# A change to a kernel

A Trainium2 kernel in raw Bass. Each change is traced through the code before it is run; then its result is given, and at the end why.

## The inputs

From the reference program:

~~~python
D_MODEL = 2048
BATCH = 1
SEQ = 256
DEPTH = 2
N_A_LAYERS = DEPTH // 2
N_B_LAYERS = DEPTH - N_A_LAYERS
SSM_WIDTH = D_MODEL // 2
SSM_GROUP = 16
SSM_GROUPS = SSM_WIDTH // SSM_GROUP
SSM_STATE = 64
DT_MIN = 0.001
DT_MAX = 0.1
N_HEADS = 16
HEAD_DIM = 128
N_KV_HEADS = 4
HEADS_PER_KV = N_HEADS // N_KV_HEADS
ATTN_WIDTH = N_HEADS * HEAD_DIM
KV_WIDTH = N_KV_HEADS * HEAD_DIM
N_BRANCH = 3
CMP_BLOCK = 32
CMP_STRIDE = 16
SEL_BLOCK = 64
N_SELECT = 16
WINDOW = 512
Q_BLOCK = 64
B_IN_WIDTH = ATTN_WIDTH * (1 + N_BRANCH) + N_BRANCH * N_HEADS
LN_EPS = 1e-5
DEEPNORM_ALPHA = (2 * DEPTH) ** 0.25
DEEPNORM_BETA = (8 * DEPTH) ** -0.25
MASK_VALUE = -1e30
FORCE_SCORE = 1e6
DEPTH_2 = 1
EPS = 1e-6
CHUNK = 64
A_HEADS = 8
A_DK = 128
A_DV = 128
A_WIDTH = A_HEADS * A_DV
B_QK_HEADS = 4
B_V_HEADS = 8
B_DK = 128
B_DV = 128
B_WIDTH = B_V_HEADS * B_DV
CONV = 4
B_CONV_CH = 2 * B_QK_HEADS * B_DK + B_WIDTH
MIX_WIDTH = A_WIDTH + B_WIDTH
P_HEADS = 8
N_KEYS = 128
P_DKEY = 256
def setup_inputs(seed=0):
    out = dict(first_inputs(seed))
    for name, value in second_inputs(seed + 1).items():
        if name != "x":
            out[name + "_2"] = value
    return out
def setup_inputs(seed=0):
    import zlib
    import numpy as np
    out = dict(_drawn_inputs(seed))
    spreads = {}
    factors = {'a_lam_re': 64.0,
     'a_lam_im': 29.016,
     'a_log_dt': 31.488,
     'a_b_re': 34.808,
     'a_b_im': 36.864,
     'a_c_re': 34.184,
     'a_c_im': 34.304,
     'a_b_glu': 61.037,
     'cmp_pos_k': 64.0,
     'cmp_pos_v': 8.0,
     'hgrn_norm_g_2': 57.886,
     'gdn_norm_g_2': 58.392,
     'final_norm_g_2': 24.596,
     'ffn_norm_g_2': 19.873}
    for name, (base, spread) in spreads.items():
        noise = np.random.default_rng([zlib.crc32(name.encode()), seed]).standard_normal(out[name].shape)
        drawn = base * np.exp(spread * noise) if base else spread * noise
        out[name] = jnp.asarray(drawn.astype(out[name].dtype))
    for name, factor in factors.items():
        out[name] = (out[name] * factor).astype(out[name].dtype)
    return out
~~~

## The kernel

This version passes the check below. Parts that the changes do not touch are left out, as marked.

~~~python
import itertools
from contextlib import ExitStack
import numpy as np
import concourse.bass as bass
from concourse import mybir
F32 = mybir.dt.float32
F32R = mybir.dt.float32r
BF16 = mybir.dt.bfloat16
U32 = mybir.dt.uint32
ALU = mybir.AluOpType
ACT = mybir.ActivationFunctionType
AX = mybir.AxisListType
P = 128
T = 256
TT = T // P
D = 2048
KC = D // P
PIECES = 4
# ... lines 19 to 21 left out
BANKS = 3
BANK = 512
# ... lines 24 to 29 left out
SCALE = float(HD) ** -0.5
NEG = -1e30
LN_EPS = 1e-5
ALPHA = 4.0 ** 0.25
EPS = 1e-6
AH = 8
CH = 32
NCH = P // CH
BVH, BQH = 8, 4
PH, NKEY, TOPK = 8, 128, 16
N_A_IN, N_GLU, N_A_OUT, N_KV, N_B_IN, N_B_OUT, N_IN2, N_OUT2, N_WQ = 8, 2, 4, 12, 32, 8, 28, 8, 8
# ... lines 41 to 76 left out
        self.eng, self.own, self.n = eng, own, {}
    def __call__(self, ins, sem=None):
        sem = self.own if sem is None else sem
# ... lines 80 to 86 left out
        self.mem = ctx.enter_context(nc.sbuf_tensor("mem", [P, MEM], F32))
        self.rounded = ctx.enter_context(nc.sbuf_tensor("rounded", [P, ROUNDED], F32R))
        self.ps = ctx.enter_context(nc.psum_tensor("ps", [P, 8, BANK], F32))
# ... lines 90 to 92 left out
        self.multiplied = self.sem("multiplied")
        self.bank_free = self.sem("bank_free")
# ... lines 95 to 102 left out
    def sem(self, name):
        handle = self.nc.alloc_semaphore(name)
        self.part.append(handle)
        return handle
# ... lines 107 to 112 left out
    def at(self, off, n):
        assert WORK0 + off + n <= MEM, (off, n)
        return self.mem[:, WORK0 + off:WORK0 + off + n]
    def split_x(self, low, at=0, n=KC * T):
        return self.rounded[:, X_HIGH + at:X_HIGH + at + n], self.at(low, n // 2).bitcast(BF16)
    def split_small(self, low, n, at=0):
# ... lines 119 to 130 left out
    def stream(self, sp, upto, ahead=True):
        upto = min(PIECES * upto + (RAW if ahead else 0), PIECES * AT_EXPERTS + RAW)
# ... lines 133 to 173 left out
        for n, (i, half, kk) in enumerate(KINDS[part % 2]):
# ... lines 175 to 203 left out
    def split_and_drain(self, eng, first, n, split, emit=None):
# ... lines 205 to 217 left out
    def transposes(self, src, dst, upto, head=None):
        nc, ps = self.nc, self.ps
        self.phase += 1
        full, copied = self.sem(f"turned_{self.phase}"), self.sem(f"turned_out_{self.phase}")
# ... lines 222 to 251 left out
        def head(block):
            rows, var, root, normed = (self.sem(f"{n}_{self.phase}") for n in
                                       ("ln_rows", "ln_var", "ln_root", "ln_done"))
            @block.scalar
            def _(act):
                act.dma_start(g, self.ins["ln_g"][layer]).then_inc(rows, 16)
                act.dma_start(b, self.ins["ln_b"][layer]).then_inc(rows, 16)
                act.wait_ge(var, 1)
                nc.scalar.activation(st[:, 56:58], st[:, 52:54], ACT.Sqrt).then_inc(root, 1)
            @block.vector
            def _(dve):
                v = self.stepper(dve, self.vstep)
                for tt in range(TT):
                    for c in range(4):
                        v(nc.vector.bn_stats(st[:, 24 * tt + 6 * c:24 * tt + 6 * c + 6],
                                             x[:, tt * D + c * 512:tt * D + c * 512 + 512]))
                    v(nc.vector.bn_aggr(st[:, 48 + 2 * tt:50 + 2 * tt], st[:, 24 * tt:24 * tt + 24]))
                nc.vector.tensor_scalar(st[:, 52:54], st[:, 49:52:2], LN_EPS, None, ALU.add).then_inc(var, 1)
                dve.wait_ge(root, 1)
                v(nc.vector.reciprocal(st[:, 58:60], st[:, 56:58]))
                dve.wait_ge(rows, 32)
                for tt in range(TT):
                    xs = x[:, tt * D:(tt + 1) * D]
                    v(nc.vector.tensor_scalar(xs, xs, st[:, 48 + 2 * tt:49 + 2 * tt], st[:, 58 + tt:59 + tt],
                                              ALU.subtract, ALU.mult))
                    v(nc.vector.tensor_tensor(xs, xs, g, ALU.mult))
                    v(nc.vector.tensor_tensor(out[:, tt * D:(tt + 1) * D], xs, b, ALU.add), normed)
            return [(normed, TT)]
# ... lines 280 to 287 left out
        rows, sums, msq, root = (self.sem(f"{n}_{tag}") for n in ("rms_row", "rms_sums", "rms_mean", "rms_root"))
# ... lines 289 to 310 left out
        nc, ps = self.nc, self.ps
# ... lines 312 to 330 left out
STEP = 4
# ... lines 332 to 335 left out
def s5_mixer_states(k):
    nc, ps, ins = k.nc, k.ps, k.ins
# ... lines 338 to 367 left out
    S_BANK, Y_BANK = (4, 0), (4, 6)
# ... lines 369 to 694 left out
def s5_output(k):
    nc, ps = k.nc, k.ps
    gel, uz, small = k.at(S5_GEL, 2048), k.at(S5_UZ, 4096), k.s5["small"]
    z = uz[:, 2048:]
    sig, yy, sz = k.at(25600, 2048), k.at(27648, 2048), k.at(29696, 2048)
# ... lines 700 to 724 left out
    with nc.Block() as block:
# ... lines 726 to 736 left out
        def _(act):
# ... lines 738 to 742 left out
            for n in range(N_GLU):
# ... lines 744 to 747 left out
                for sub in range(4):
                    j = 4 * n + sub
                    last = nc.scalar.activation(sig[:, j * T:(j + 1) * T],
# ... lines 751 to 759 left out
        def _(dve):
# ... lines 761 to 774 left out
            for n in range(N_A_OUT):
# ... lines 776 to 780 left out
                for tt in range(TT):
                    cols = slice(tt * D + n * 512, tt * D + n * 512 + 512)
                    last = nc.vector.scalar_tensor_tensor(out=dst[:, cols], in0=x[:, cols], scalar=ALPHA,
# ... lines 784 to 792 left out
    nc, ps = k.nc, k.ps
# ... lines 794 to 809 left out
def compress(k):
    nc, ps = k.nc, k.ps
# ... lines 812 to 818 left out
    w_in, pos_sum, pos_out, hid_sum, hid_out, out_sum, c_out = (
        k.sem(n) for n in "cmp_weights pos_sum pos_copied hidden_sum hidden_gelu cmp_sum cmp_copied".split())
    n = KVH * NCMP
    with nc.Block() as block:
# ... lines 823 to 829 left out
        def _(pe):
            pe.wait_ge(w_in, 96)
            for i in range(2):
                src = kv[:, 2 * i * BANK:(2 * i + 2) * BANK].rearrange("p (h t) -> p h t", t=T)
# ... lines 834 to 866 left out
    for tt in range(TT):
# ... lines 868 to 873 left out
def attention_inputs(k):
    nc, ps = k.nc, k.ps
    hT, q, z = k.split_x(H1_LOW), k.at(QT, 4096), k.at(Z, 12288)
    gate, w = k.at(GATE, TT * 48), k.at(W_GATE, KC * 48)
    parts = k.split_small(ATT, KC * 48)
    w_in, w_high, w_low, g_sum = k.sem("gate_weights"), k.sem("gate_w_high"), k.sem("gate_w_low"), k.sem("gate_sum")
    with nc.Block() as block:
# ... lines 881 to 891 left out
        def _(dve):
            k.split_and_drain(dve, AT_B_IN, N_B_IN, k.low)
            dve.wait_ge(w_high, 1)
            nc.vector.tensor_tensor(parts[1], w, parts[0].bitcast(F32), ALU.subtract).then_inc(w_low, 1)
        @block.scalar
        def _(act):
# ... lines 898 to 904 left out
            nc.scalar.activation(gate.rearrange("p (a n) -> p a n", a=TT),
                                 ps[:, 6, 0:TT * 64].rearrange("p (a n) -> p a n", a=TT)[:, :, 0:48],
                                 ACT.Sigmoid).then_inc(g_sum, 1)
            act.wait_ge(g_sum, 2)
def attention(k):
    nc, ps = k.nc, k.ps
    kv, q, z, gate, y = k.at(KV, 6144), k.at(QT, 4096), k.at(Z, 12288), k.at(GATE, TT * 48), k.at(Y, 4096)
    kcT, vc = k.at(KC_T, KVH * NCMP), k.at(VC, KVH * HD)
    o = ATT
    tri = k.at(o, P)
# ... lines 915 to 921 left out
    st = [k.at(o + 3712 + 16 * i, 16) for i in range(2)]
    (masks, c_scores, c_raised, c_exp, c_norm, s_ready, m_ready, e_ready, turned, c_turned, pt_ready, ct_ready, o_ready,
     o_read) = (k.sem("att_" + n) for n in (
# ... lines 925 to 931 left out
        at = (tile + g // 2) * BANK + kb * 256 + (g % 2) * HD
        return kv[:, at:at + HD]
    with nc.Block() as block:
# ... lines 935 to 999 left out
        def _(act):
            def exps(i):
# ... lines 1002 to 1007 left out
                for b in range(2):
                    a(nc.scalar.activation(prob[i % 2][:, b * T:b * T + n], ps[:, i % 2, b * T:b * T + n], ACT.Exp,
                                           bias=st[i % 2][:, 2 + b:3 + b], scale=SCALE,
                                           accum_out=st[i % 2][:, 4 + b:5 + b]), e_ready if b else None)
# ... lines 1012 to 1019 left out
            for tt in range(TT):
                act.wait_ge(c_raised, tt + 1)
                nc.scalar.activation(ce[:, tt * 240:(tt + 1) * 240], ce[:, tt * 240:(tt + 1) * 240], ACT.Exp,
                                     scale=SCALE).then_inc(c_exp, 1)
# ... lines 1024 to 1101 left out
AF, AQ, AI = 8192, 10240, 12288
PRB, QKV, TOK = 14336, 18432, 22528
CM, UM, TM, QM = 14336, 16384, 18432, 20480
NM, AM, QKT = 26624, 28672, 30720
MASKS, GDN_SMALL, BA, W_BETA, BETA_LOW = 32768, 34176, 34752, 34784, 35040
HG_LG, HG_TRI, GAINS, NORM_ST, HG_FAC, SQ = 35168, 35232, 35264, 35520, 35680, 35744
XN_LOW = 36896
KA, EN, ZB, ZA, HB, KTOK, HG_ST, HG_ATT, RESET, QA = (14336, 16384, 18432, 20480, 22528, 24576, 26624, 28672, 30720, 32768)
# ... lines 1110 to 1120 stand in the diff
    normed_x = k.sem("xn_ready")
    xT = k.split_x(XN_LOW)
    k.transposes(k.at(8192, 4096), xT, AT_IN2, lambda block: (
        k.rms_scale(block, k.at(H2, 4096), "attn_norm_g_2", k.at(12288, 2048), k.at(14336, 16), k.at(8192, 4096),
                    "in2", normed_x) or [(normed_x, TT)]))
    first, n_pieces = PIECES * AT_IN2, PIECES * N_IN2
    w, ba, parts = k.at(W_BETA, KC * 16), k.at(BA, 32), k.split_small(BETA_LOW, KC * 16)
    src, qkv, tok, cw = k.at(PRB, 4096), k.at(QKV, 4096), k.at(TOK, 4096), k.at(GDN_SMALL, 64)
# ... lines 1129 to 1137 left out
    mix = k.at(MIX, 4096)
    th = lambda a: a.rearrange("p (t h) -> p t h", t=TT)
    m3 = lambda a: a.rearrange("p (n s) -> p n s", s=P)
    h3 = lambda a: a.rearrange("p (h d) -> p h d", h=BVH)
    half = lambda a, f: a[:, f * 1024:(f + 1) * 1024]
    wide = lambda b: ps[:, b:b + 2, :].rearrange("p b n -> p (b n)")
    tok4 = tok.rearrange("p (t c d) -> p t c d", t=TT, d=P)
    qk4 = tok4[:, :, 0:8, :]
# ... lines 1146 to 1154 stand in the diff
    gains, nst, sq = k.at(GAINS, 256), k.at(NORM_ST, 160), k.at(SQ, 1024)
    z = [k.at(ZA, 2048), k.at(ZB, 2048)]
    mixT = mh, ml = k.split_x(MIX_LOW)
    w_in, w_high, w_low, b_sum, ba_ready, conv_in, masks_in, row_in, lb_in, gains_in = (k.sem("mx_" + n) for n in (
        "beta_weights beta_w_high beta_w_low beta_sum beta_copied conv_weights masks rows lower_bounds gains").split())
    conv, silu, turned, copied = (k.sem("cv_" + n) for n in "convolved silu turned copied".split())
    (beta_done, soft_in, soft_exp, soft_add, soft_ln, a_exp, ss_in, ss_root, normed, qk_turned, qk_copied, gc_in, gc_sum,
     gc_copied, gb_ready, gr_sum, gr_read, d_ready, d_exp, e_ready, v_scaled) = (k.sem("gg_" + n) for n in (
         "beta low exp one_plus log a_exp squares roots normed qk_turned qk_copied g_ready gc_sum gc_copied g_spread "
         "gc_rows rows_read diffs exps small_exp values_scaled").split())
    (kk_sum, n_ready, c_ready, q_sum, q_copied, du_sum, t_done, u_done, first_turned) = (k.sem("gs_" + n) for n in (
        "kk_sum n_ready c_ready q_sum q_copied du_sum t_done u_done c0_turned").split())
    (vn_sum, vn_ready, kd_ready, o_sum, s_sum, s_ready, ks_sum, r_ready, qs_sum, qs_read, o0_out, o1_out) = (
        k.sem("go_" + n) for n in (
            "values_sum values kd_ready out_sum state_sum state ks_sum r_ready qs_sum qs_read out0_copied out1").split())
    (lb_exp, sig, f_ready, logged, centred, exps, scaled, kturned, kt_ready, att_ready, att_masked, ds_ready,
# ... lines 1171 to 1177 stand in the diff
        return "channel" if n < 16 * PIECES else "token"
    with nc.Block() as block:
        @block.sync
        def _(sp):
            sp.dma_start(w, k.ins["w_beta"]).then_inc(w_in, 16)
            sp.dma_start(cw, k.ins["conv_w"]).then_inc(conv_in, 16)
            sp.dma_start(rows, k.ins["gdn_rows"]).then_inc(row_in, 16)
            sp.dma_start(masks[:, 0:4 * P], k.ins["masks2"][:, 0:4 * P]).then_inc(masks_in, 16)
            sp.dma_start(levels, k.ins["masks2"][:, 4 * P + CH:]).then_inc(masks_in, 16)
            sp.dma_start(lg[:, 0:16], k.ins["hgrn_lb"]).then_inc(lb_in, 16)
            sp.dma_start(tri, k.ins["masks2"][:, 4 * P:4 * P + CH]).then_inc(lb_in, 16)
            sp.dma_start(gains, k.ins["head_norms"]).then_inc(gains_in, 16)
            k.stream(sp, AT_OUT2)
        @block.tensor
        def _(pe):
            at = [0]
            def upto(p):
                for n in range(at[0], p):
                    k.piece(pe, first + n, xT, kind(n))
                at[0] = max(at[0], p)
# ... lines 1198 to 1216 left out
            head = lambda a, h: a[:, h * P:(h + 1) * P]
# ... lines 1218 to 1264 left out
            for lv in range(1, NL):
                for f in range(2):
                    p = AT_LEVELS + 4 * (lv - 1) + 2 * f
                    upto(p)
                    pe.wait_ge(u_done, 2 * lv + f)
                    pe.wait_ge(c_ready, 2 * lv + f + 1)
                    for n in range(8):
                        to = f * 1024 + n * P
# ... lines 1273 to 1275 left out
                    pe.wait_ge(q_copied, 2 * (lv - 1) + f + 1)
                    pe.wait_ge(t_done, min(2 * lv + f, 2 * NL - 2))
                    for n in range(8):
                        to = f * 1024 + n * P
                        mm = nc.tensor.matmul(block_of(4, n), tm[:, to:to + P], head(qm[f], n), start=True, stop=True)
                    if lv < NL - 1:
                        for n in range(8):
                            to = f * 1024 + n * P
# ... lines 1284 to 1291 left out
            eight(4, lambda h: head(um, h), lambda h: head(v_of(0), h)).then_inc(vn_sum, 1)
# ... lines 1293 to 1295 left out
            eight(6, lambda h: head(kd, h), lambda h: head(vn, h)).then_inc(s_sum, 1)
            eight(4, lambda h: head(am, h), lambda h: head(vn, h)).then_inc(o_sum, 1)
# ... lines 1298 to 1302 left out
            eight(6, k1, lambda h: head(state, h)).then_inc(ks_sum, 1)
            eight(4, q1, lambda h: head(state, h)).then_inc(qs_sum, 1)
            upto(AT_VALUES1)
            pe.wait_ge(r_ready, 1)
            eight(6, lambda h: head(um, 8 + h), lambda h: head(r, h)).then_inc(vn_sum, 1)
            upto(AT_OUT1)
            pe.wait_ge(vn_ready, 2)
# ... lines 1310 to 1316 stand in the diff
                        to = h * T + tt * P + c * CH
                        mm = nc.tensor.matmul(ps[32 * c:32 * c + 32, 3, tt * 256 + h * CH:tt * 256 + (h + 1) * CH],
                                              ka[:, to:to + CH], qa[:, to:to + CH], start=True, stop=True)
            mm.then_inc(att_ready, 1)
            upto(AT_KTURN)
# ... lines 1322 to 1330 left out
            pe.wait_ge(k.bank_free, drained(19))
            pe.wait_ge(att_masked, TT)
            for cc in range(HG_CH):
                tt, c = divmod(cc, NCH)
                rs = slice(32 * c, 32 * c + 32)
                if cc:
                    pe.wait_ge(hs_ready, cc)
                if cc < HG_CH - 1:
                    for h in range(AH):
                        mm = nc.tensor.matmul(ps[:, 4 + h // 4, (h % 4) * P:(h % 4) * P + P],
# ... lines 1341 to 1366 stand in the diff
                        mm = nc.tensor.transpose(ps[:, b, c * T + tt * P:c * T + tt * P + P],
                                                 mix[:, tt * D + kc * P:tt * D + kc * P + P], k.ident)
                mm.then_inc(full, 1)
        @block.scalar
        def _(act):
            a = k.stepper(act, k.astep)
            at = [0]
            def drain(s):
# ... lines 1375 to 1383 left out
                ins.then_inc(k.bank_free, 1)
            def upto(p):
                for n in range(at[0], min(p + HIGH_AHEAD, n_pieces)):
                    k.high(act, first + n)
                    if n >= PIECES + HIGH_AHEAD and (n - HIGH_AHEAD) % PIECES == 0:
                        drain((n - HIGH_AHEAD) // PIECES - 1)
                at[0] = max(at[0], min(p + HIGH_AHEAD, n_pieces))
            def convolved(s):
                for j in (2 * s, 2 * s + 1):
                    act.wait_ge(conv, j + 1)
                    nc.scalar.activation(qkv[:, j * T:(j + 1) * T], qkv[:, j * T:(j + 1) * T], ACT.Silu).then_inc(silu, 1)
# ... lines 1395 to 1402 left out
            upto(AT_BETA + 1)
            act.wait_ge(b_sum, 1)
            nc.scalar.copy(ba, ps[:, 3, 0:32]).then_inc(ba_ready, 1)
            act.wait_ge(soft_in, 1)
# ... lines 1407 to 1412 stand in the diff
            upto(9)
            convolved(0)
            upto(12)
            act.wait_ge(d_ready, 1)
            a(nc.scalar.activation(nm, nm, ACT.Exp, scale=-1.0), d_exp)
# ... lines 1418 to 1467 left out
            nc.scalar.copy(mix[:, 1024:2048], wide(4)).then_inc(o0_out, 1)
            upto(AT_VALUES1)
            act.wait_ge(vn_sum, 2)
# ... lines 1471 to 1509 stand in the diff
        @block.vector
        def _(dve):
            v = k.stepper(dve, k.vstep)
            tt_, ts_, stt = nc.vector.tensor_tensor, nc.vector.tensor_scalar, nc.vector.scalar_tensor_tensor
            at = [0]
            def upto(p):
                for n in range(at[0], min(p + LOW_AHEAD, n_pieces)):
                    k.low(dve, first + n)
                at[0] = max(at[0], min(p + LOW_AHEAD, n_pieces))
            def convolve(j):
                upto(2 * j + 6 - j % 2)
                dve.wait_ge(k.bank_free, drained(j // 2))
                x, y = src[:, j * T:(j + 1) * T], qkv[:, j * T:(j + 1) * T]
                wj = [cw[:, 4 * j + n:4 * j + n + 1] for n in range(4)]
                v(ts_(y, x, wj[3], None, ALU.mult))
                for n in range(3):
                    s = 3 - n
                    v(stt(out=y[:, s:], in0=x[:, 0:T - s], scalar=wj[n], in1=y[:, s:], op0=ALU.mult, op1=ALU.add),
                      conv if n == 2 else None)
            def level_mask(lv, f):
                mask = levels[:, lv * P:(lv + 1) * P].unsqueeze(1).to_broadcast([P, 8, P])
                v(tt_(m3(half(cm, f)), m3(half(nm, f)), mask, ALU.mult), c_ready)
# ... lines 1532 to 1537 stand in the diff
            dve.wait_ge(ba_ready, 1)
            v(tt_(th(small["x"]), th(ba)[:, :, 8:16], dt, ALU.add))
            v(ts_(small["relu"], small["x"], 0.0, None, ALU.max))
            v(ts_(small["low"], small["x"], -1.0, None, ALU.mult))
            v(tt_(small["low"], small["low"], small["x"], ALU.min), soft_in)
            upto(AT_BETA + 1)
            dve.wait_ge(soft_exp, 1)
# ... lines 1545 to 1550 stand in the diff
            v(tt_(th(small["g"]), th(small["relu"]), small["na"][:, 0:8].unsqueeze(1).to_broadcast([P, TT, 8]), ALU.mult),
              gc_in)
            v(nc.vector.tensor_copy(m3(xt), small["g"].unsqueeze(2).to_broadcast([P, 16, P])), gb_ready)
            dve.wait_ge(conv_in, 16)
            convolve(0)
            convolve(1)
# ... lines 1557 to 1612 left out
            eye = k.ident.unsqueeze(1).to_broadcast([P, 8, P])
            for f in range(2):
                level_mask(0, f)
                upto(30 + f)
            for f in range(2):
                v(tt_(m3(half(tm, f)), eye, m3(half(cm, f)), ALU.subtract), t_done)
# ... lines 1619 to 1634 stand in the diff
            for lv in range(1, NL):
                for f in range(2):
                    i = 2 * (lv - 1) + f
                    upto(AT_LEVELS + 2 * i)
                    dve.wait_ge(du_sum, i + 1)
                    v(tt_(half(um, f), half(um, f), wide(4), ALU.subtract), u_done)
                    if lv < NL - 1:
# ... lines 1642 to 1647 stand in the diff
                        v(tt_(tok4[:, tt, 8:16, :], tok4[:, tt, 8:16, :],
                              small["beta"][:, tt * 8:tt * 8 + 8].unsqueeze(2).to_broadcast([P, 8, P]), ALU.mult),
                          v_scaled)
                    if i == 10:
                        kt = tok[:, 512:1024].rearrange("p (h d) -> p h d", h=BQH).unsqueeze(2).to_broadcast(
                            [P, BQH, 2, P])
                        ek = small["ekd"][:, 0:8].rearrange("p (h r) -> p h r", r=2).unsqueeze(3).to_broadcast(
                            [P, BQH, 2, P])
                        v(tt_(kd.rearrange("p (h r d) -> p h r d", h=BQH, r=2), kt, ek, ALU.mult), kd_ready)
            upto(AT_READ)
            dve.wait_ge(ks_sum, 1)
            v(tt_(h3(r), h3(wide(6)), spread("bg", 1), ALU.mult))
# ... lines 1660 to 1734 stand in the diff
                f = fac.rearrange("p (h n) -> p h n", h=AH)[:, :, cc:cc + 1].to_broadcast([P, AH, P])
                dve.wait_ge(ds_ready, cc + 1)
                if cc == 0:
                    v(tt_(n3, d3, f, ALU.mult), hs_ready)
                else:
                    if cc >= 2:
# ... lines 1741 to 1771 stand in the diff
    k.project_residual(AT_OUT2, N_OUT2, mixT, k.at(H2, 4096), 1.0, k.at(H3, 4096), AT_WQ)
def token_head(k, base, tt, h):
    return k.at(base + (h // 2) * BANK + tt * 256 + (h % 2) * P, P)
# ... lines 1775 to 1784 left out
GROWS, GCOLS = YACC + 768, YACC + 1792
# ... lines 1786 to 1794 left out
def peer_norm(k):
    nc = k.nc
    normed, k.spilled = k.sem("hn_ready"), k.sem("rows_spilled")
    k.h3_rows = nc.dram_tensor("h3_rows", (P, TT * D), F32, kind="Internal").ap()
    def head(block):
        @block.sync
        def _(sp):
            sp.dma_start(k.h3_rows, k.at(H3, 4096)).then_inc(k.spilled, 16)
        k.rms_scale(block, k.at(H3, 4096), "ffn_norm_g_2", k.at(4096, 2048), k.at(6144, 16), k.at(0, 4096), "ffn",
                    normed)
        return [(normed, TT)]
    k.transposes(k.at(0, 4096), k.split_x(HN_LOW), AT_WQ, head)
def peer(k):
    nc, ps = k.nc, k.ps
# ... lines 1809 to 1812 left out
    at = lambda i, n=512: k.at(TOPS + 512 * i, n)
    top, top_i, top_f = at(0), at(1).bitcast(U32), at(2)
    best, pos, half_u, e1, e2, gate, pf = (at(3 + i, 256) for i in range(7))
# ... lines 1816 to 1823 left out
    cols = [k.at(GCOLS + 512 * b, 512) for b in range(2)]
    gparts = [k.split_small(P + 256 * i - WORK0, 512, 512 * i) for i in range(2)]
    keys_in, copied, sums, raised, e_done, chosen, turned, e_out = (k.sem("pq_" + n) for n in (
        "keys copied sums raised exps chosen turned turned_out").split())
    rows_ready, cols_ready, product, placed, merged = (k.sem("gm_" + n) for n in (
        "rows_ready cols_ready product placed merged").split())
    stored, gelu_done, gated, g_high, g_low, y_full, y_free, reloaded = (k.sem("ex_" + n) for n in (
# ... lines 1831 to 1835 left out
    PER = 2 * PIECES * BODY
# ... lines 1837 to 1860 left out
    with nc.Block() as block:
        @block.sync
        def _(sp):
            def load(c, tile, part, m=0, looped=False):
                sp.wait_ge(k.low_done, m * PER + (c - RAW + 1))
                at_ = PIECES * tile + part
                src = (k.ins["experts"][bass.ds(m * PER + at_, 1)].rearrange("a p n -> (a p) n") if looped
                       else k.ins["experts"][at_])
                sp.dma_start(k.raw(c % RAW), src).then_inc(k.landed[c % RAW], 16)
# ... lines 1870 to 1882 left out
        def _(pe):
            def scores(h):
                pe.wait_ge(k.bank_free, AT_WQ + h + 1 + BANKS)
                if h >= 5:
                    pe.wait_ge(copied, h - 4)
                for tt in range(TT):
                    for c in (2 * h, 2 * h + 1):
                        to = tt * 256 + (c % 2) * P
# ... lines 1891 to 1904 left out
            def up(j, m, looped):
                if j == LEAD and not looped:
                    pe.wait_ge(stored, STORED)
                elif j >= LEAD:
                    pe.wait_ge(gated, m * BODY + (j - 2))
# ... lines 1910 to 1939 left out
            def down(j, m, looped):
                pe.wait_ge(g_low, m * BODY + (j + 1))
                if j == 0 and not looped:
                    pe.wait_ge(gated, LEAD)
                    pe.wait_ge(placed, GATE_GROUPS)
                for part in range(PIECES):
                    c = v_piece(j, part)
                    pe.wait_ge(k.low_done, m * PER + (c + 1))
                    for tt in range(TT):
                        n = 8 * j + 2 * part + tt
                        if j == WITH_UP:
                            pe.wait_ge(gated if 2 * part + tt < 4 else y_free,
# ... lines 1952 to 1955 left out
                        for i, half in itertools.product((0, 1, 2) if tt == 0 else (2, 1, 0), range(2)):
# ... lines 1957 to 1959 left out
                            mm = nc.tensor.matmul(ps[:, bank, :], a, b,
# ... lines 1961 to 1963 left out
                                                  skip_group_check=True)
# ... lines 1965 to 1980 left out
            piece = 0
# ... lines 1982 to 1988 left out
        def _(act):
# ... lines 1990 to 2007 left out
            def step(j, m, looped):
                if looped or 1 <= j <= WITH_UP:
                    gelu(u_piece(j + LEAD - 1, PIECES - 1), (j + LEAD - 1) % 3, m)
                act.wait_ge(gated, m * BODY + (j + 1))
# ... lines 2012 to 2022 left out
            for h in range(PH):
# ... lines 2024 to 2029 left out
                nc.scalar.copy(qry[:, h * BANK:(h + 1) * BANK], ps[:, (AT_WQ + h) % BANKS, :]).then_inc(k.bank_free, 1)
                if h:
                    copy(h - 1)
            for j in range(STORED):
# ... lines 2034 to 2038 left out
                if j == 6:
                    act.wait_ge(raised, 1)
                    nc.scalar.activation(gate, gate, ACT.Exp).then_inc(e_done, 1)
            piece = 0
# ... lines 2043 to 2055 left out
        def _(dve):
            v = k.stepper(dve, k.vstep)
            tt_, ts_ = nc.vector.tensor_tensor, nc.vector.tensor_scalar
# ... lines 2059 to 2090 left out
            f4 = top_f.rearrange("p (n a j) -> p n a j", a=2, j=TOPK)
# ... lines 2092 to 2106 left out
            half = n_rows // 2
            shape4 = [P, half, TOPK, TOPK]
            def pick(places, op, marks, values, dst):
                for f in range(2):
                    own = slice(f * half, (f + 1) * half)
# ... lines 2112 to 2290 left out
def build(nc, shapes):
    ins = {name: nc.dram_tensor(name, shape, F32, kind="ExternalInput").ap() for name, shape in shapes.items()}
# ... lines 2293 to 2303 left out
~~~

## The check

Each version is built for the chip and then run in the instruction-level simulator with its race detector on. The run must end, and the outputs must be finite and agree with the reference within bounds. A version can fail by a data race, a semaphore race, a deadlock, NaN or inf, wrong values, a read of memory that it has not written, or a refusal by the build. The simulator fills memory that was never written with NaN and refuses most reads of bytes that still belong to an earlier tile. The race detector takes semaphore waits and drains, with what follows from them, as order. Queue order serves between TensorE's matmuls and transposes, except in the row-tile case below; on another engine it does not order a compute instruction's write after an earlier compute instruction's read, whatever the distance. It also counts as data races, when nothing orders them, two engines on one PSUM bank and 32-partition quadrant, reads included; two matmuls from different row tiles of one tiling mode into one bank and quadrant; and two Pool instructions in which different Q7 cores both read or both write the same 16 partitions, the cores being counted from each operand's start partition. A wait on an engine's compute instruction covers its earlier compute instructions. Most reads of SBUF or PSUM bytes last written under another tensor's name are refused, padding included.

## Change 1, to the kernel above

~~~diff
--- before.py
+++ after.py
@@ -1110,11 +1110,12 @@
 TRIU, TRIU_S, TRIL, TRIL_S, LEVELS = 0, P, 2 * P, 3 * P, 4 * P
 NL = 7
 HG_CH = T // CH
-AT_BETA, AT_GC, AT_GR, AT_QK, AT_KK, AT_FIRST, AT_LEVELS = 3, 9, 11, 28, 30, 32, 34
-AT_TURN = (15, 15, 23, 23, 31, 33, 41, 43)
+AT_BETA, AT_GC, AT_GR, AT_QK, AT_KK, AT_FIRST, AT_LEVELS = 3, 9, 11, 28, 30, 32, 36
+AT_TURN = (15, 15, 23, 23, 31, 33, 43, 45)
 AT_VALUES = AT_LEVELS + 4 * (NL - 1)
 AT_STATE, AT_READ, AT_VALUES1, AT_OUT1 = AT_VALUES + 1, AT_VALUES + 3, AT_VALUES + 5, AT_VALUES + 6
-AT_ATT, AT_KTURN, AT_CHUNKS, CHUNK_GAP = 76, 77, 82, 3
+AT_ATT, AT_KTURN, AT_CHUNKS, CHUNK_GAP = AT_OUT1 + 17, AT_OUT1 + 18, AT_OUT1 + 21, 2
+AT_MIX = PIECES * N_IN2 - 2
 HIGH_AHEAD, LOW_AHEAD = 5, 4
 def second_mixers(k):
     nc, ps = k.nc, k.ps
@@ -1146,9 +1147,10 @@
     v_of = lambda tt: tok[:, tt * D + 1024:(tt + 1) * D]
     spread = lambda name, tt: small[name][:, tt * 8:tt * 8 + 8].unsqueeze(2).to_broadcast([P, BVH, P])
     aq, af = k.at(AQ, 2048), k.at(AF, 2048)
-    qa, ka, hb, ktok, en, reset = (k.at(o, 2048) for o in (QA, KA, HB, KTOK, EN, RESET))
+    qa, ka, hb, ktok, en = (k.at(o, 2048) for o in (QA, KA, HB, KTOK, EN))
+    reset = k.at(RESET, 1024)
     st = [k.at(HG_ST + 1024 * i, 1024) for i in range(2)]
-    att = [k.at(HG_ATT + 256 * i, 256) for i in range(2)]
+    att = [k.at(HG_ATT + 1024 * i, 1024) for i in range(2)]
     fac, lg, tri = k.at(HG_FAC, 64), k.at(HG_LG, 64), k.at(HG_TRI, CH)
     lb, oml = lg[:, 48:56], lg[:, 56:64]
     chunks = lambda a: a.rearrange("p (n c) -> p n c", c=CH)
@@ -1171,7 +1173,8 @@
      ho_ready, hs_ready, fac_in, ho_copied) = (k.sem("hg_" + n) for n in (
          "lb_ready sigmoids f_ready log_f centred exps scaled turned k_tokens att_ready att_masked ds_ready "
          "out_ready state_ready fac_in out_copied").split())
-    mean, root, gated, full, split = (k.sem("gn_" + n) for n in "means roots gated mix_turned mix_high".split())
+    squared, mean, root, gated, full, split = (k.sem("gn_" + n) for n in
+                                               "squares means roots gated mix_turned mix_high".split())
     def drained(s):
         return AT_IN2 + s + 1 + BANKS
     def kind(n):
@@ -1310,7 +1313,7 @@
             pe.wait_ge(qs_read, 1)
             eight(4, lambda h: head(am, 8 + h), lambda h: head(vn, h)).then_inc(o_sum, 1)
             upto(AT_ATT)
-            pe.wait_ge(scaled, 1 + AH)
+            pe.wait_ge(scaled, 2 + AH)
             for tt in range(TT):
                 for c in range(NCH):
                     for h in range(AH):
@@ -1341,26 +1344,30 @@
                                               ktok[rs, tt * 1024 + h * P:tt * 1024 + h * P + P],
                                               token_head(k, AI, tt, h)[rs], start=True, stop=True)
                     mm.then_inc(ds_ready, 1)
-                if cc == NCH:
-                    pe.wait_ge(ho_copied, 2)
-                for h in range(AH):
-                    out = ps[rs, 6 + h // 4, (h % 4) * P:(h % 4) * P + P]
-                    mm = nc.tensor.matmul(out, att[tt][rs, h * CH:(h + 1) * CH], token_head(k, AI, tt, h)[rs],
-                                          start=True, stop=(cc == 0))
-                    if cc:
+                outs = [(6 + h // 4, slice((h % 4) * P, (h % 4) * P + P)) for h in range(AH)]
+                if c == 0:
+                    if tt:
+                        pe.wait_ge(ho_copied, 2)
+                    for h, (b, cols) in enumerate(outs):
+                        mm = nc.tensor.matmul(ps[:, b, cols], head(att[tt], h), token_head(k, AI, tt, h), start=True,
+                                              stop=True, skip_group_check=True)
+                if cc:
+                    for h, (b, cols) in enumerate(outs):
                         to = h * T + cc * CH
-                        mm = nc.tensor.matmul(out, qa[:, to:to + CH], st[cc % 2][:, h * P:(h + 1) * P],
-                                              start=False, stop=True)
+                        mm = nc.tensor.matmul(ps[rs, b, cols], qa[:, to:to + CH], st[cc % 2][:, h * P:(h + 1) * P],
+                                              start=False, stop=True, skip_group_check=True)
                 mm.then_inc(ho_ready, 1)
                 upto(AT_CHUNKS + CHUNK_GAP * (cc + 1))
-            upto(n_pieces)
+            upto(AT_MIX)
             for i, b in enumerate((4, 5, 6, 7, 0, 1, 2, 3)):
                 if i == 0:
                     pe.wait_ge(gated, 2)
                     pe.wait_ge(ho_copied, 4)
                 if i == 4:
+                    upto(n_pieces)
                     pe.wait_ge(k.bank_free, drained(N_IN2 - 1))
-                    pe.wait_ge(gated, 4)
+                if i >= 4:
+                    pe.wait_ge(gated, 2 + TT * (b + 1))
                 for c in range(2):
                     for tt in range(TT):
                         kc = 2 * b + c
@@ -1407,6 +1414,8 @@
             a(nc.scalar.activation(small["ex"], small["low"], ACT.Exp), soft_exp)
             act.wait_ge(row_in, 16)
             a(nc.scalar.activation(small["na"][:, 0:8], rows[:, 0:8], ACT.Exp), a_exp)
+            act.wait_ge(lb_exp, 1)
+            a(nc.scalar.activation(lg[:, 24:40], lg[:, 24:40], ACT.Exp), fac_in)
             upto(AT_BETA + 2)
             act.wait_ge(soft_add, 1)
             a(nc.scalar.activation(small["ex"], small["ex"], ACT.Ln), soft_ln)
@@ -1471,39 +1480,49 @@
             nc.scalar.copy(vn, wide(6)).then_inc(vn_ready, 1)
             act.wait_ge(o1_out, 1)
             act.wait_ge(k.bank_free, drained(11))
-            a(nc.scalar.activation(hb, af, ACT.Sigmoid), sig)
-            a(nc.scalar.activation(ka, af, ACT.Sigmoid, scale=-1.0), sig)
-            upto(AT_OUT1 + 2)
-            act.wait_ge(lb_exp, 1)
-            nc.scalar.activation(lg[:, 24:40], lg[:, 24:40], ACT.Exp).then_inc(fac_in, 1)
-            upto(AT_OUT1 + 4)
-            act.wait_ge(f_ready, 1)
-            nc.scalar.activation(hb, hb, ACT.Ln).then_inc(logged, 1)
-            upto(AT_OUT1 + 7)
-            act.wait_ge(centred, 1)
-            a(nc.scalar.activation(qa, hb, ACT.Exp), exps)
-            act.wait_ge(centred, 2)
-            a(nc.scalar.activation(en, hb, ACT.Exp, scale=-1.0), exps)
+            for f in range(2):
+                upto(AT_OUT1 + 1 + f)
+                a(nc.scalar.activation(half(hb, f), half(af, f), ACT.Sigmoid), sig)
+                a(nc.scalar.activation(half(ka, f), half(af, f), ACT.Sigmoid, scale=-1.0), sig)
+            for f in range(2):
+                upto(AT_OUT1 + 5 + f)
+                act.wait_ge(f_ready, f + 1)
+                a(nc.scalar.activation(half(hb, f), half(hb, f), ACT.Ln), logged)
+            for f in range(2):
+                upto(AT_OUT1 + 10 + 2 * f)
+                act.wait_ge(centred, f + 1)
+                a(nc.scalar.activation(half(qa, f), half(hb, f), ACT.Exp), exps)
+                a(nc.scalar.activation(half(en, f), half(hb, f), ACT.Exp, scale=-1.0), exps)
             a(nc.scalar.activation(fac, fac, ACT.Exp), exps)
-            upto(AT_KTURN)
+            def squares(i, tt):
+                for h in range(8):
+                    to, o = tt * D + i * 1024 + h * P, 16 * i + 8 * tt + h
+                    a(nc.scalar.activation(sq[:, h * P:(h + 1) * P], mix[:, to:to + P], ACT.Square,
+                                           accum_out=nst[:, o:o + 1]), squared)
+            def roots(i):
+                act.wait_ge(mean, 2 - i)
+                a(nc.scalar.activation(nst[:, 64 + 16 * i:80 + 16 * i], nst[:, 32 + 16 * i:48 + 16 * i], ACT.Sqrt), root)
+            upto(AT_ATT - 2)
+            squares(1, 0)
+            upto(AT_ATT)
+            squares(1, 1)
+            upto(AT_KTURN + 1)
             for n in range(4):
                 act.wait_ge(kturned, n + 1)
                 nc.scalar.copy(ktok[:, n * BANK:(n + 1) * BANK], ps[:, 4 + n, :]).then_inc(kt_ready, 1)
+            upto(AT_CHUNKS + 1)
+            roots(1)
             for tt in range(TT):
                 upto(AT_CHUNKS + CHUNK_GAP * (NCH * (tt + 1) - 1) + 1)
                 act.wait_ge(ho_ready, NCH * (tt + 1))
                 for n in range(2):
                     a(nc.scalar.copy(mix[:, tt * D + n * BANK:tt * D + (n + 1) * BANK], ps[:, 6 + n, :]), ho_copied)
-                if tt == 0:
-                    upto(AT_CHUNKS + CHUNK_GAP * (NCH + 1))
-                    act.wait_ge(mean, 1)
-                    a(nc.scalar.activation(nst[:, 64:80], nst[:, 32:48], ACT.Sqrt), root)
+                squares(0, tt)
+            upto(AT_CHUNKS + CHUNK_GAP * HG_CH)
+            roots(0)
             upto(n_pieces)
             for s in range((n_pieces - 1 - HIGH_AHEAD) // PIECES, N_IN2):
                 drain(s)
-                if s == N_IN2 - 2:
-                    act.wait_ge(mean, 2)
-                    a(nc.scalar.activation(nst[:, 80:96], nst[:, 48:64], ACT.Sqrt), root)
             for i, b in enumerate((4, 5, 6, 7, 0, 1, 2, 3)):
                 act.wait_ge(full, i + 1)
                 nc.scalar.copy(mh[:, b * BANK:(b + 1) * BANK], ps[:, b, :]).then_inc(split, 1)
@@ -1532,6 +1551,10 @@
             upto(0)
             dve.wait_ge(w_high, 1)
             tt_(parts[1], w, parts[0].bitcast(F32), ALU.subtract).then_inc(w_low, 1)
+            dve.wait_ge(lb_in, 32)
+            v(tt_(lg[:, 16:24], lg[:, 0:8], lg[:, 8:16], ALU.max))
+            v(tt_(lg[:, 24:32], lg[:, 0:8], lg[:, 16:24], ALU.subtract))
+            v(tt_(lg[:, 32:40], lg[:, 8:16], lg[:, 16:24], ALU.subtract), lb_exp)
             upto(AT_BETA)
             dt = rows[:, 8:16].unsqueeze(1).to_broadcast([P, TT, 8])
             dve.wait_ge(row_in, 16)
@@ -1545,6 +1568,11 @@
             v(ts_(small["ex"], small["ex"], 1.0, None, ALU.add), soft_add)
             dve.wait_ge(a_exp, 1)
             v(ts_(small["na"][:, 0:8], small["na"][:, 0:8], -1.0, None, ALU.mult))
+            dve.wait_ge(fac_in, 1)
+            v(tt_(lg[:, 40:48], lg[:, 24:32], lg[:, 32:40], ALU.add))
+            v(nc.vector.reciprocal(lg[:, 40:48], lg[:, 40:48]))
+            v(tt_(lb, lg[:, 24:32], lg[:, 40:48], ALU.mult))
+            v(ts_(oml, lb, -1.0, 1.0, ALU.mult, ALU.add))
             upto(AT_BETA + 3)
             dve.wait_ge(soft_ln, 1)
             v(tt_(small["relu"], small["relu"], small["ex"], ALU.add))
@@ -1619,16 +1647,6 @@
                 convolve(12 + f)
             for f in range(2):
                 dve.wait_ge(first_turned, f + 1)
-                if f == 0:
-                    for j in (14, 15):
-                        dve.wait_ge(k.bank_free, drained(7))
-                        x, y = src[:, j * T:(j + 1) * T], qkv[:, j * T:(j + 1) * T]
-                        wj = [cw[:, 4 * j + n:4 * j + n + 1] for n in range(4)]
-                        v(ts_(y, x, wj[3], None, ALU.mult))
-                        for n in range(3):
-                            s = 3 - n
-                            v(stt(out=y[:, s:], in0=x[:, 0:T - s], scalar=wj[n], in1=y[:, s:], op0=ALU.mult,
-                                  op1=ALU.add), conv if n == 2 else None)
                 v(tt_(m3(half(um, f)), eye, m3(wide(4 + 2 * f)), ALU.subtract), u_done)
                 level_mask(1, f)
                 upto(32 + f)
@@ -1642,6 +1660,8 @@
                         v(tt_(half(tm, f), half(tm, f), wide(6), ALU.subtract), t_done)
                         upto(AT_LEVELS + 2 * i + 1)
                         level_mask(lv + 1, f)
+                    if lv == 1:
+                        convolve(14 + f)
                     if i in (7, 9):
                         tt = (i - 7) // 2
                         dve.wait_ge(copied, 8)
@@ -1660,75 +1680,66 @@
             v(tt_(r, v_of(1), r, ALU.subtract), r_ready)
             dve.wait_ge(qs_sum, 1)
             v(tt_(h3(oq), h3(wide(4)), spread("egc", 1), ALU.mult), qs_read)
-            dve.wait_ge(lb_in, 32)
-            v(tt_(lg[:, 16:24], lg[:, 0:8], lg[:, 8:16], ALU.max))
-            v(tt_(lg[:, 24:32], lg[:, 0:8], lg[:, 16:24], ALU.subtract))
-            v(tt_(lg[:, 32:40], lg[:, 8:16], lg[:, 16:24], ALU.subtract), lb_exp)
             upto(AT_OUT1 - 1)
             dve.wait_ge(o_sum, 2)
             v(tt_(mix[:, D + 1024:2 * D], oq, wide(4), ALU.add), o1_out)
             v(nc.vector.memset(reset, 1.0))
             v(nc.vector.memset(chunks(reset)[:, :, 0:1], 0.0))
-            upto(AT_OUT1 + 1)
-            dve.wait_ge(fac_in, 1)
-            v(tt_(lg[:, 40:48], lg[:, 24:32], lg[:, 32:40], ALU.add))
-            v(nc.vector.reciprocal(lg[:, 40:48], lg[:, 40:48]))
-            v(tt_(lb, lg[:, 24:32], lg[:, 40:48], ALU.mult))
-            v(ts_(oml, lb, -1.0, 1.0, ALU.mult, ALU.add))
-            dve.wait_ge(sig, 2)
-            for h in range(AH):
-                bh = hb[:, h * T:(h + 1) * T]
-                v(ts_(bh, bh, oml[:, h:h + 1], lb[:, h:h + 1], ALU.mult, ALU.add), f_ready if h == AH - 1 else None)
-            upto(AT_OUT1 + 3)
-            def squares(i):
-                for tt in range(TT):
-                    own = mix[:, tt * D + i * 1024:tt * D + i * 1024 + 1024]
-                    o = 16 * i + 8 * tt
-                    v(tt_(sq, own, own, ALU.mult))
-                    v(nc.vector.tensor_reduce(nst[:, o:o + 8], m3(sq), AX.X, ALU.add))
-                o = 16 * i
-                v(ts_(nst[:, 32 + 16 * (1 - i):48 + 16 * (1 - i)], nst[:, o:o + 16], 1.0 / P, EPS, ALU.mult, ALU.add), mean)
-            dve.wait_ge(logged, 1)
-            v(nc.vector.tensor_tensor_scan(en, reset, hb, 0.0, ALU.mult, ALU.add))
-            upto(AT_OUT1 + 5)
-            e3 = chunks(en)
-            v(tt_(chunks(hb), e3, e3[:, :, CH // 2 - 1:CH // 2].to_broadcast([P, AH * HG_CH, CH]), ALU.subtract), centred)
-            mid, last = e3[:, :, CH // 2 - 1:CH // 2], e3[:, :, CH - 1:CH]
-            v(tt_(fac.unsqueeze(2), last, mid, ALU.subtract))
-            mid4 = en.rearrange("p (h n c) -> p h n c", h=AH, c=CH)[:, :, 1:, CH // 2 - 1]
-            f4 = fac.rearrange("p (h n) -> p h n", h=AH)[:, :, 0:HG_CH - 1]
-            v(tt_(f4, f4, mid4, ALU.add), centred)
-            upto(AT_OUT1 + 6)
-            dve.wait_ge(k.bank_free, drained(15))
-            dve.wait_ge(exps, 2)
-            v(tt_(qa, qa, aq, ALU.mult), scaled)
-            for h in range(AH):
-                kh = ka[:, h * T:(h + 1) * T]
-                v(stt(out=kh, in0=kh, scalar=oml[:, h:h + 1], in1=en[:, h * T:(h + 1) * T], op0=ALU.mult, op1=ALU.mult),
-                  scaled)
-                if h == 3:
-                    upto(AT_OUT1 + 8)
-            upto(AT_ATT - 2)
-            dve.wait_ge(exps, 3)
+            upto(AT_OUT1 + 2)
+            for tt in range(TT):
+                v(nc.vector.memset(att[tt], 0.0))
+            for f in range(2):
+                upto(AT_OUT1 + 4 + f)
+                dve.wait_ge(sig, 2 * f + 2)
+                for h in range(4 * f, 4 * f + 4):
+                    bh = hb[:, h * T:(h + 1) * T]
+                    v(ts_(bh, bh, oml[:, h:h + 1], lb[:, h:h + 1], ALU.mult, ALU.add), f_ready if h % 4 == 3 else None)
+            for f in range(2):
+                upto(AT_OUT1 + 7 + f)
+                dve.wait_ge(logged, f + 1)
+                v(nc.vector.tensor_tensor_scan(half(en, f), reset, half(hb, f), 0.0, ALU.mult, ALU.add))
+            for f in range(2):
+                upto(AT_OUT1 + 9 + 2 * f)
+                e3, fh = chunks(half(en, f)), fac[:, 32 * f:32 * f + 32]
+                mid, last = e3[:, :, CH // 2 - 1:CH // 2], e3[:, :, CH - 1:CH]
+                v(tt_(chunks(half(hb, f)), e3, mid.to_broadcast([P, 4 * HG_CH, CH]), ALU.subtract))
+                v(tt_(fh.unsqueeze(2), last, mid, ALU.subtract))
+                mid4 = half(en, f).rearrange("p (h n c) -> p h n c", h=4, c=CH)[:, :, 1:, CH // 2 - 1]
+                f4 = fh.rearrange("p (h n) -> p h n", h=4)[:, :, 0:HG_CH - 1]
+                v(tt_(f4, f4, mid4, ALU.add), centred)
+            for f in range(2):
+                upto(AT_OUT1 + 13 + 2 * f)
+                dve.wait_ge(k.bank_free, drained(15))
+                dve.wait_ge(exps, 2 * f + 2)
+                v(tt_(half(qa, f), half(qa, f), half(aq, f), ALU.mult), scaled)
+                for h in range(4 * f, 4 * f + 4):
+                    kh = ka[:, h * T:(h + 1) * T]
+                    v(stt(out=kh, in0=kh, scalar=oml[:, h:h + 1], in1=en[:, h * T:(h + 1) * T], op0=ALU.mult,
+                          op1=ALU.mult), scaled)
+            upto(AT_ATT + 1)
+            dve.wait_ge(exps, 5)
             dve.wait_ge(att_ready, 1)
             for tt in range(TT):
-                v(tt_(att[tt].rearrange("p (h c) -> p h c", c=CH),
-                      ps[:, 3, tt * 256:tt * 256 + 256].rearrange("p (h c) -> p h c", c=CH),
-                      tri.unsqueeze(1).to_broadcast([P, AH, CH]), ALU.mult), att_masked)
-            upto(AT_KTURN)
-            squares(1)
-            def gate(i, tt, piece):
+                for c in range(NCH):
+                    rs = slice(CH * c, CH * c + CH)
+                    v(tt_(att[tt][rs].rearrange("p (h s) -> p h s", s=P)[:, :, CH * c:CH * c + CH],
+                          ps[rs, 3, tt * 256:tt * 256 + 256].rearrange("p (h c) -> p h c", c=CH),
+                          tri[rs].unsqueeze(1).to_broadcast([CH, AH, CH]), ALU.mult),
+                      att_masked if c == NCH - 1 else None)
+            def means(i):
+                v(ts_(nst[:, 32 + 16 * i:48 + 16 * i], nst[:, 16 * i:16 * i + 16], 1.0 / P, EPS, ALU.mult, ALU.add), mean)
+            def one_over(i):
+                v(nc.vector.reciprocal(nst[:, 96 + 16 * i:112 + 16 * i], nst[:, 64 + 16 * i:80 + 16 * i]))
+            def rooted(i, tt):
                 own = m3(mix[:, tt * D + i * 1024:tt * D + i * 1024 + 1024])
-                zz = m3(z[i][:, tt * 1024:(tt + 1) * 1024])
-                o = 96 + 16 * (1 - i) + 8 * tt
-                if piece == 0:
-                    v(tt_(own, own, nst[:, o:o + 8].unsqueeze(2).to_broadcast([P, 8, P]), ALU.mult))
-                elif piece == 1:
-                    v(tt_(own, own, gains[:, i * P:(i + 1) * P].unsqueeze(1).to_broadcast([P, 8, P]), ALU.mult))
-                else:
-                    v(tt_(own, own, zz, ALU.mult), gated)
+                o = 96 + 16 * i + 8 * tt
+                v(tt_(own, own, nst[:, o:o + 8].unsqueeze(2).to_broadcast([P, 8, P]), ALU.mult))
+                v(tt_(own, own, gains[:, i * P:(i + 1) * P].unsqueeze(1).to_broadcast([P, 8, P]), ALU.mult))
+            def gate(i, tt, at=0, n=1024):
+                own = mix[:, tt * D + i * 1024 + at:tt * D + i * 1024 + at + n]
+                v(tt_(own, own, z[i][:, tt * 1024 + at:tt * 1024 + at + n], ALU.mult), gated)
             for cc in range(HG_CH - 1):
-                upto(AT_CHUNKS + CHUNK_GAP * cc)
+                upto(AT_CHUNKS + CHUNK_GAP * cc + 2)
                 new = st[(cc + 1) % 2]
                 d3 = ps[:, 4:6, :].rearrange("p b n -> p (b n)").rearrange("p (h d) -> p h d", h=AH)
                 n3 = new.rearrange("p (h d) -> p h d", h=AH)
@@ -1741,31 +1752,33 @@
                         dve.wait_ge(ho_ready, cc)
                     v(tt_(n3, st[cc % 2].rearrange("p (h d) -> p h d", h=AH), d3, ALU.add))
                     v(tt_(n3, n3, f, ALU.mult), hs_ready)
-                upto(AT_CHUNKS + CHUNK_GAP * cc + 1)
-                if cc == 5:
+                if cc == 0:
+                    dve.wait_ge(squared, 16)
+                    means(1)
+                if cc == 3:
                     dve.wait_ge(gains_in, 16)
                     dve.wait_ge(root, 1)
-                    v(nc.vector.reciprocal(nst[:, 96:112], nst[:, 64:80]))
-                    gate(1, 0, 0)
-                    gate(1, 1, 0)
-                if cc == 6:
-                    gate(1, 0, 1)
-                    gate(1, 1, 1)
-            upto(AT_CHUNKS + CHUNK_GAP * (HG_CH - 1))
+                    one_over(1)
+            for tt in range(TT):
+                rooted(1, tt)
+                upto(AT_CHUNKS + CHUNK_GAP * HG_CH + tt)
+            dve.wait_ge(squared, 32)
+            means(0)
             dve.wait_ge(k.bank_free, drained(23))
-            gate(1, 0, 2)
-            gate(1, 1, 2)
-            upto(AT_CHUNKS + CHUNK_GAP * (HG_CH - 1) + 1)
-            dve.wait_ge(ho_copied, 4)
-            squares(0)
+            gate(1, 0)
+            upto(AT_CHUNKS + CHUNK_GAP * HG_CH + 2)
+            gate(1, 1)
+            upto(AT_CHUNKS + CHUNK_GAP * HG_CH + 3)
+            dve.wait_ge(root, 2)
+            one_over(0)
+            for tt in range(TT):
+                rooted(0, tt)
+                upto(AT_CHUNKS + CHUNK_GAP * HG_CH + 4 + tt)
             upto(n_pieces)
-            dve.wait_ge(root, 2)
-            v(nc.vector.reciprocal(nst[:, 112:128], nst[:, 80:96]))
-            for piece in range(3):
-                if piece == 2:
-                    dve.wait_ge(k.bank_free, drained(N_IN2 - 1))
+            for n in range(4):
+                dve.wait_ge(k.bank_free, drained(24 + n))
                 for tt in range(TT):
-                    gate(0, tt, piece)
+                    gate(0, tt, 256 * n, 256)
             for i, b in enumerate((4, 5, 6, 7, 0, 1, 2, 3)):
                 dve.wait_ge(split, i + 1)
                 tt_(ml[:, b * BANK:(b + 1) * BANK], ps[:, b, :], mh[:, b * BANK:(b + 1) * BANK].bitcast(F32), ALU.subtract)
~~~

### Trace

**Step 1. Hunks in order.**
- Constants: AT_LEVELS 34→36, AT_TURN tail 43, 45; AT_ATT, AT_KTURN and AT_CHUNKS become relative to AT_OUT1; CHUNK_GAP 3→2; new AT_MIX.
- Buffers: `reset` 2048→1024; `att` 256→1024 each.
- New semaphore `squared`.
- PE: `scaled` wait 9→10; chunk outputs restructured over banks 6 and 7; mix turn split at AT_MIX, with `gated` waits per bank.
- ACT: `fac_in` exp moved early; sigmoid, Ln and Exp split in halves; squares moved to ACT.
- DVE: `lb` work moved early; special convolution of j = 14, 15 removed and put in the levels loop; HGRN halves; masks per chunk; gates re-cut.

**Step 2. Constants.** AT_VALUES = 36+24 = 60, AT_VALUES1 = 65, AT_OUT1 = 66, AT_ATT = 83, AT_KTURN = 84, AT_CHUNKS = 87. n_pieces = 112. The last chunk point is 87+16 = 103, and AT_MIX = 26·4... resolved: PIECES·N_IN2−2 = 4·28−2 = 110. The order is monotone.

**Step 3. Space.** `att` takes 28672..29696 and 29696..30720, ending where `reset` begins; `reset` ends at 31744. AM also starts at 28672. Does the memset hit `am` while it is read? DVE does `dve.wait_ge(o_sum, 2)` before `memset(att[tt], 0.0)`, and the last `head(am, 8 + h)` matmuls carry that increment. Ordered.

**Step 4. Early lower bounds.** DVE waits `lb_in` 32, both DMAs of that semaphore (2·16). It then raises `lb_exp`; ACT exponentiates `lg[:, 24:40]` and raises `fac_in`; DVE waits for it before the sum. ACT reaches this after `a_exp`, which DVE does not gate on anything later. No cycle.

**Step 5. Moved convolution: addresses.** `src = k.at(PRB, 4096)` covers 14336..18432. With T = 256, j = 14 reads 14336+3584 = 17920..18176 and j = 15 reads 18176..18432. UM is 16384 and the next constant, TM, is 18432, so a 2048-column `um` fills 16384..18432. Its second half is 17408..18432, which contains both inputs. The definition of `um` is in omitted lines, but printed uses fix its width at 2048 (`half(um, f)`, `head(um, 8 + h)`), and UM leaves exactly that.

**Step 6. Order before the change.** At f = 0 DVE did `dve.wait_ge(k.bank_free, drained(7))` and convolved 14 and 15. Only afterwards came the two `v(tt_(m3(half(um, f)), eye, ..., u_done)` writes. So drain(7) had written `src`, and its columns had been consumed, before `um` half 1 was written. The removed block took this wait with it.

**Step 7. Order after it.** The first_turned loop now writes half 0 and half 1 behind waits for `first_turned` 1 and 2, with no `drained(7)` wait. The preceding `convolve(12 + f)` calls wait for `drained(6)`. The first `drained(7)` wait is inside `convolve(14 + f)` at lv == 1, after `u_done` has reached 2 and `du_sum` has been met.

**Step 8. Does something else order drain(7) before the `um` write?** ACT issues drain(s) when n−5 = 4(s+1), so s = 7 comes at n = 37, reached at `upto(33)` or later. PE issues first_turned around piece 32. Its projection bank for step 8 (pieces 32..35) needs drain 5 with three banks, so PE progress does not imply drain 7 either. Part of ACT's code here is omitted; no printed line closes the gap. ACT writes 17920..18432 from bank 7 mod 3, and DVE writes the same bytes as `um` half 1, with no common semaphore. PE later reads `um` at lv = 1, f = 1 after only `u_done`. This is a write-write race.

**Step 9. If a hidden ACT order did exist.** Then `convolve(14)` would read `um` values instead of projections, since DVE itself overwrote them. Channels 14 and 15 (value heads) would be wrong. Either way the move fails. A cycle through an omitted `convolved(7)` ahead of the first q copy is also conceivable, but those lines are not shown.

**Step 10. Chunk output in PSUM.** For tt, at c == 0, eight matmuls with `start=True` write banks 6 and 7, four heads per bank, over all 128 partitions. The Trainium skill's PSUM page says that such a matmul clears the written bits of the whole 2 KiB bank over the quadrants it writes. Head 3's start therefore clears the bits of heads 0, 1 and 2 in bank 6; head 7 does the same in bank 7. At cc = 1, rows 32..63, `start=False` for head 0 finds clear bits and overwrites the attention term; only heads 3 and 7 add. The earlier code paired start and accumulate per head, before the next start. `skip_group_check=True` silences the group check here. cc = 0 adds nothing, cc = 4 onward (rows 0..31 of tt = 1) loses it too. So the values are wrong for six of eight heads.

**Step 11. Zeros in `att`.** The full 128-row product needs off-diagonal blocks zero. The memset covers all 1024 columns and partitions, and the mask writes only the [rs, 32c..32c+32] block per head. `tri[rs]` and `att[tt][rs]` share a start quadrant. `att_masked` is raised once per tt, at c = 3, and PE waits for 2. Sound.

**Step 12. HGRN halves.** `sig` reaches 4; DVE waits 2 and 4. `exps` reaches 5 (four halves plus `fac`); waits 2, 4, 5 agree. `scaled` receives 2+8 = 10, matching `2 + AH`. A scan over 1024 columns restarts at the chunk's zero, so halving keeps values. These counts close.

**Step 13. Norms.** `squared` gets 16 for i = 1 and 32 in total; DVE waits 16, 32. `roots(1)` waits mean 1 and `roots(0)` mean 2. ACT's `roots(1)` comes before `ho_copied`; DVE's `means(1)` is at cc = 0 after `ds_ready` 1, whose PE work does not need ACT's later copies. No cycle. Gates: i = 1 gives `gated` 2; each n adds 2, so bank b waits 2+2(b+1), ending at 10. Bank b holds 256 mix columns, matching n = b.

**Step 14. Weighing.** Two faults stand. The overwritten-bits fault gives finite wrong values on every schedule, visible at the comparison. The lost `drained(7)` wait leaves ACT's drain and DVE's `um` write on the same bytes unordered, much earlier in the phase and visible to the race detector. It rests on `um` lying at UM. The forecast is a data race, with wrong values as the alternative.

Verdict before the run: it fails with a data race (chance of passing: 7 in 100).

### Result

The version failed with a data race.

~~~text
RaceCondition: Single-core race (core 0)
WRITE(mem) without proper synchronization with prior op WRITE(mem) which is Activation instruction #586, but this WRITE is only synchronized with Activation instructions through #582.
Prior Instruction I-13165 : ACT TensorCopy wait:S[multiplied]>=296 out=[dt.float32@mem_set+24720:[[45776, 128], [1, 512]]] in=[dt.float32@ps_set+512:[[4096, 128], [1, 512]]]  update:S[bank_free]++1
Current Instruction I-13913 : DVE TensorTensor wait:S[gs_c0_turned]>=2 out=[dt.float32@mem_set+24208:[[45776, 128], [1, 1024]]] in=[dt.float32@mem_set:[[45776, 128], [0, 8], [1, 128]], dt.float32@ps_set+3072:[[4096, 128], [1, 1024]]] op=AluOpType.subtract  update:S[gs_u_done]++1
~~~

## Trying a fix

Steps 5 to 8 found it: Activation #586, the copy into 24720, is `drain(7)`; DVE's 1024-column write at 24208 is `um` half 1, synchronized only through #582. The `drained(7)` wait and both convolutions must precede it. Step 10's `start=True` is mended too.

~~~diff
--- before.py
+++ after.py
@@ -1350,6 +1350,6 @@
                         pe.wait_ge(ho_copied, 2)
                     for h, (b, cols) in enumerate(outs):
-                        mm = nc.tensor.matmul(ps[:, b, cols], head(att[tt], h), token_head(k, AI, tt, h), start=True,
-                                              stop=True, skip_group_check=True)
+                        mm = nc.tensor.matmul(ps[:, b, cols], head(att[tt], h), token_head(k, AI, tt, h),
+                                              start=(h % 4 == 0), stop=True, skip_group_check=True)
                 if cc:
                     for h, (b, cols) in enumerate(outs):
@@ -1536,6 +1536,7 @@
                     k.low(dve, first + n)
                 at[0] = max(at[0], min(p + LOW_AHEAD, n_pieces))
-            def convolve(j):
-                upto(2 * j + 6 - j % 2)
+            def convolve(j, ahead=True):
+                if ahead:
+                    upto(2 * j + 6 - j % 2)
                 dve.wait_ge(k.bank_free, drained(j // 2))
                 x, y = src[:, j * T:(j + 1) * T], qkv[:, j * T:(j + 1) * T]
@@ -1648,4 +1649,7 @@
             for f in range(2):
                 dve.wait_ge(first_turned, f + 1)
+                if f == 0:
+                    convolve(14, False)
+                    convolve(15, False)
                 v(tt_(m3(half(um, f)), eye, m3(wide(4 + 2 * f)), ALU.subtract), u_done)
                 level_mask(1, f)
@@ -1661,6 +1665,4 @@
                         upto(AT_LEVELS + 2 * i + 1)
                         level_mask(lv + 1, f)
-                    if lv == 1:
-                        convolve(14 + f)
                     if i in (7, 9):
                         tt = (i - 7) // 2
~~~

The `drained(7)` wait and both reads of `src` again precede `um` half 1, without an added `upto`. One start per bank clears banks 6 and 7 once; the other heads overwrite, then every chunk adds. The `conv` total stays 16. The risk is a further fault in the moved stream points or left-out ACT lines, hidden until now by the early stop. A pass is more likely than not. Chance of passing: 72 in 100.

The patched version passed the check.

The run confirms that the two edits together pass; the patched version was not run on a chip. The patch cures the race by order and adds no wait of a new kind. It gives up the move of `convolve(14 + f)` into the levels loop. Placed at `f == 0`, it also holds back `um` half 0, which shares no bytes with those inputs. By the byte ranges, `f == 1`, before half 1, would be early enough; part of ACT's and PE's code that it would have to fit is left out. The `start=(h % 4 == 0)` edit was not run alone. It starts each bank once for each `tt`, so twice in all, and chunk cc = 0 has no accumulating matmul; the text of the try is loose on both points.

## Why change 1 failed

The rule is the checker's: two engines' writes to the same bytes need an order that semaphore waits or drains give. In the earlier kernel the deleted block's wait and reads stood ahead of both `um` writes.

The second fault's rule is in the skill's PSUM page: a start clears the written bits of its whole bank over the quadrants it writes. So a start must not come in a bank and quadrant where an earlier group still has an accumulating matmul to run. Groups on disjoint columns that are open there together can share the one start of the first matmul.

A chip would be harmed by the race. By the code either order fails: a late drain can destroy part of `um`, and an early one leaves the late convolution reading `um` values.

The trace in hindsight. The forecast of a data race was right. Steps 5 to 8 decided it, and the message's addresses confirm that `um` lies at UM, which step 5 inferred. It also settles step 8's doubt about a hidden ACT order: none covered drain 7.

One detail of step 8 is inexact: before the lv = 1, f = 1 work the PE waits for `c_ready` and for `q_copied` as well as `u_done`. No wait printed there protects the earlier DVE write from drain 7, so the conclusion stands. Step 9's possible cycle was a guess and was not run.

The second fault, step 10's eight `start=True` matmuls, is likely real by the skill's PSUM page, but no run shows it alone. The patched version does not have it: each bank is cleared once for each `tt`, before its chunks accumulate, and the later heads find clear bits and overwrite.

To carry over. When a block that reads a buffer is moved later, check whether another name reuses those bytes in between, and which wait leaves with the block. When several matmuls with `start=True` share a PSUM bank before their accumulating partners run, check which written bits the last start leaves.
